# A change to a kernel

A Trainium2 kernel in Tile. Each change is traced through the code before it is run; then its result is given, and at the end why.

## The inputs

From the reference program:

~~~python
D_MODEL = 1024
BATCH = 1
SEQ = 2048
DEPTH = 2
N_MEM = 256
N_MIXERS = 2
N_A = (DEPTH + 1) // 2
N_B = DEPTH // 2
MIX_WIDTH = D_MODEL
MEM_HEADS = 4
MEM_HEAD_DIM = MIX_WIDTH // 4 // MEM_HEADS
MEM_WIDTH = MEM_HEADS * MEM_HEAD_DIM
MIXER_WIDTH = MIX_WIDTH - MEM_WIDTH
GLA_HEADS = 4
GLA_DV = MIXER_WIDTH // GLA_HEADS
GLA_DK = GLA_DV // 2
GLA_HK = GLA_HEADS * GLA_DK
GLA_GATE_RANK = 16
GLA_GATE_TAU = 16.0
GLA_CHUNK = 64
GLA_IN = 2 * GLA_HK + MIXER_WIDTH + GLA_GATE_RANK + MEM_WIDTH + MIX_WIDTH
DIL_GROUPS = ((128, 1), (512, 4), (2048, 16))
DIL_HEADS = 6
DIL_HEAD_DIM = MIXER_WIDTH // DIL_HEADS
DIL_IN = len(DIL_GROUPS) * 3 * MIXER_WIDTH + MEM_WIDTH + MIX_WIDTH
ROPE_THETA = 500000.0
ROPE_DIM = DIL_HEAD_DIM // 4
NORM_EPS = 1e-6
kernel_name = "hybrid_gla_dilated_memxattn"
_drawn_inputs = setup_inputs
def setup_inputs(seed: int = 0) -> dict:
    key = jax.random.key(seed)
    ks = jax.random.split(key, 16)
    f32 = jnp.float32
    nrm = lambda k, shape, scale: jax.random.normal(k, shape, f32) * scale
    return {
        "x": nrm(ks[0], (BATCH, SEQ, D_MODEL), 1.0),
        "mem": nrm(ks[1], (BATCH, N_MEM, D_MODEL), 1.0),
        "mem_norm_w": 1.0 + nrm(ks[2], (D_MODEL,), 0.02),
        "norm_w": 1.0 + nrm(ks[3], (DEPTH, D_MODEL), 0.02),
        "w_memkv": nrm(ks[4], (DEPTH, D_MODEL, 2 * MEM_WIDTH), D_MODEL ** -0.5),
        "w_out": nrm(ks[5], (DEPTH, MIX_WIDTH, D_MODEL), MIX_WIDTH ** -0.5),
        "w_in_a": nrm(ks[6], (N_A, D_MODEL, GLA_IN), D_MODEL ** -0.5),
        "w_gate_up": nrm(ks[7], (N_A, GLA_GATE_RANK, GLA_HK), GLA_GATE_RANK ** -0.5),
        "b_gate": nrm(ks[8], (N_A, GLA_HK), 0.1),
        "gla_norm_w": 1.0 + nrm(ks[9], (N_A, GLA_DV), 0.02),
        "w_in_b": nrm(ks[10], (N_B, D_MODEL, DIL_IN), D_MODEL ** -0.5),
        "final_norm_w": 1.0 + nrm(ks[11], (D_MODEL,), 0.02),
    }
def setup_inputs(seed=0):
    import zlib
    import numpy as np
    out = dict(_drawn_inputs(seed))
    spreads = {}
    factors = {'mem_norm_w': 8.0,
     'norm_w': 3.057,
     'b_gate': 2.872,
     'gla_norm_w': 5.984,
     'final_norm_w': 2.829}
    for name, (base, spread) in spreads.items():
        noise = np.random.default_rng([zlib.crc32(name.encode()), seed]).standard_normal(out[name].shape)
        drawn = base * np.exp(spread * noise) if base else spread * noise
        out[name] = __import__('jax').numpy.asarray(drawn.astype(out[name].dtype))
    for name, factor in factors.items():
        out[name] = (out[name] * factor).astype(out[name].dtype)
    return out
~~~

## The kernel

This version passes the check below. Parts that the changes do not touch are left out, as marked.

~~~python
import math
from contextlib import ExitStack
import concourse.bass as bass
import concourse.tile as tile
from concourse import mybir
F32 = mybir.dt.float32
F32R = mybir.dt.float32r
F16 = mybir.dt.float16
BF16 = mybir.dt.bfloat16
I32 = mybir.dt.int32
AF = mybir.ActivationFunctionType
ALU = mybir.AluOpType
AX = mybir.AxisListType
P = 128
T = 2048
D = 1024
KT = 8
NB = 16
# ... lines 19 to 23 left out
SQ = 2.0 ** -16
SP = 2.0 ** 14
LSP = math.log(SP)
# ... lines 27 to 29 left out
def trunk(ctx, tc, a, out):
    nc = tc.nc
    PE, V, A, G, SY = nc.tensor, nc.vector, nc.scalar, nc.gpsimd, nc.sync
    uid = [0]
    def tl(pool, shape, dt, tag):
        uid[0] += 1
        return pool.tile(shape, dt, name=f"{tag}_{uid[0]}", tag=tag)
    def pool(name, bufs=1, side="left", space=None):
        kw = {"space": space} if space is not None else {"side": side}
        return tc.tile_pool(name=name, bufs=bufs, **kw)
    PS = bass.MemoryType.PSUM
    ps_mm = ctx.enter_context(pool("ps_mm", 2, space=PS))
    ps_tr = ctx.enter_context(pool("ps_tr", 2, space=PS))
# ... lines 43 to 47 left out
    sp = ctx.enter_context(pool("small", 4))
    stg = ctx.enter_context(pool("stg", 1))
# ... lines 50 to 56 left out
    ident = cload("ident", [P, P])
# ... lines 58 to 63 left out
    def col(n=1):
        ncol[0] += n
        return cols[:, ncol[0] - n:ncol[0]]
# ... lines 67 to 74 left out
    def bcast_row(ap, n):
        return bass.AP(tensor=ap.tensor, offset=ap.offset, ap=[[0, P], [1, n]])
    def pow2(dst_s, dst_inv, src, lo, target):
        e = tl(sp, [P, 1], F32, "p2e")
        V.tensor_scalar(out=e, in0=src, scalar1=lo, scalar2=None, op0=ALU.max)
        V.tensor_scalar(out=e.bitcast(I32), in0=e.bitcast(I32), scalar1=0x7F800000,
                        scalar2=None, op0=ALU.bitwise_and)
        V.tensor_scalar(out=dst_inv, in0=e, scalar1=1.0 / target, scalar2=None, op0=ALU.mult)
# ... lines 83 to 87 left out
    def norm_scale(raw, junk, cps, dve_sq=False):
# ... lines 89 to 97 left out
        V.tensor_tensor(out=rb, in0=rm[:, 0:1], in1=rm[:, 1:2], op=ALU.add)
        tot = bank(cps)[:, 0:1]
        PE.matmul(tot, ones, rb, start=True, stop=True)
        s = tl(sp, [P, 1], F32, "ws")
        A.activation(out=s, in_=tot, func=AF.Ln, bias=tiny)
        A.activation(out=s, in_=s, func=AF.Exp, scale=-0.5, bias=lscale)
        V.tensor_scalar(out=s.bitcast(I32), in0=s.bitcast(I32), scalar1=0x7F800000, scalar2=None,
                        op0=ALU.bitwise_and)
        inv = col()
# ... lines 107 to 109 left out
        raw = tl(staging, [P, KT, n], F32, tag)
        for c0, ap in srcs:
# ... lines 112 to 115 left out
        s, inv = norm_scale(raw, [wt[:, 1, 4 * i:4 * i + 4, :].bitcast(BF16) for i in range(2)], cps, dve_sq)
# ... lines 117 to 127 left out
    def rstd_of(ss, n, dim):
        t = tl(sp, [P, n], F32, f"rs{n}")
        A.activation(out=t, in_=ss, func=AF.Ln, scale=1.0 / dim, bias=eps)
        A.activation(out=t, in_=t, func=AF.Exp, scale=-0.5)
        return t
    def rowss(x, junkp):
        j = tl(junkp, [P, D], BF16, "e")
        ss = tl(sp, [P, 1], F32, "ss")
        A.activation(out=j, in_=x, func=AF.Square, accum_out=ss)
# ... lines 137 to 146 left out
        hi, lo = fl[:, :n], fl[:, n:2 * n]
        A.activation(out=hi, in_=src, func=AF.Copy)
# ... lines 149 to 152 left out
    def mm3(o, sh, sl, mh, ml, first, last):
        PE.matmul(o, sh, mh, start=first, stop=False)
        PE.matmul(o, sh, ml, start=False, stop=False)
        PE.matmul(o, sl, mh, start=False, stop=last)
# ... lines 157 to 196 left out
        sc = col()
        V.tensor_scalar(out=sc, in0=iq, scalar1=invs[0], scalar2=0.125 / SQ, op0=ALU.mult, op1=ALU.mult)
        ov = col()
# ... lines 200 to 204 left out
        A.activation(out=q2[:, :, 0, :], in_=tv, func=AF.Copy, scale=SQ)
        V.scalar_tensor_tensor(out=q2[:, :, 1, :], in0=tv, scalar=SQ, in1=q2[:, :, 0, :], op0=ALU.mult,
                               op1=ALU.subtract)
# ... lines 208 to 216 left out
        kk, kl, vm, sc, nsc, ov = mem
        den = tl(sp, [P, 4], F32, "mden")
        mx = tl(sp, [P, 4], F32, "mmx")
        ps = []
# ... lines 221 to 239 left out
        kk, kl, vm, sc, nsc, ov = mem
        ps, den = sd
# ... lines 242 to 255 left out
        V.tensor_scalar(out=den, in0=den, scalar1=ov, scalar2=None, op0=ALU.mult)
        A.activation(out=om, in_=o[:, 256:512], func=AF.Copy)
        V.tensor_tensor(out=om, in0=o[:, 0:256], in1=om, op=ALU.add)
        omv = om.rearrange("p (h d) -> p h d", h=4)
        V.tensor_tensor(out=omv, in0=omv, in1=den.unsqueeze(2).to_broadcast([P, 4, 64]), op=ALU.mult)
    def silu(ps, n, inv, neg, dst, wk, etag="e"):
        e = tl(wk, [P, 512], F32, etag)
        for c0 in range(0, n, 512 if len(inv) == 1 else 256):
            j = c0 // 256
            w = min(n, 512) if len(inv) == 1 else 256
            V.tensor_scalar(out=e[:, c0:c0 + w], in0=ps[:, c0:c0 + w], scalar1=neg[j], scalar2=87.0,
                            op0=ALU.mult, op1=ALU.min)
        A.activation(out=e[:, :n], in_=e[:, :n], func=AF.Exp)
        A.activation(out=e[:, :n], in_=e[:, :n], func=AF.Ln, bias=one1)
        A.activation(out=e[:, :n], in_=e[:, :n], func=AF.Exp, scale=-1.0)
        for c0 in range(0, n, 512 if len(inv) == 1 else 256):
            j = c0 // 256
            w = min(n, 512) if len(inv) == 1 else 256
            V.scalar_tensor_tensor(out=dst[:, c0:c0 + w], in0=ps[:, c0:c0 + w], scalar=inv[j],
                                   in1=e[:, c0:c0 + w], op0=ALU.mult, op1=ALU.mult)
    def neg_of(inv):
        t = col()
        V.tensor_scalar(out=t, in0=inv, scalar1=-1.0, scalar2=None, op0=ALU.mult)
        return t
# ... lines 280 to 282 left out
    x1_d = tl(dram, [T, D], F32, "x1d")
    o_d = [[tl(dram, [P, T], F32, f"od{h}_{g}") for g in range(3)] for h in range(6)]
    st_d = [tl(dram, [2, 3, T], F32, f"std{h}") for h in range(6)]
    f_d = [tl(dram, [4, 3, 512], F32, f"fd{h}") for h in range(6)]
# ... lines 287 to 290 left out
    sg_d = {h: tl(dram, [P, T], F32, f"sgd{h}") for h in range(8)}
    qm_d = [tl(dram, [P, 4, 512], F16, f"qmd{c}") for c in range(4)]
    br_d = [tl(dram, [P, 4, KT, P], F32, f"brd{c}") for c in range(4)]
    pa_ctx = ctx.enter_context(ExitStack())
    wp = pa_ctx.enter_context(pool("wpa", 5))
# ... lines 296 to 298 left out
    def norm_w_scaled(i, p_, apply=True):
# ... lines 300 to 302 left out
        V.tensor_reduce(out=m, in_=nwb, axis=AX.X, op=ALU.max, apply_absolute_value=True)
        s = tl(sp, [P, 1], F32, "ws")
        inv = col()
# ... lines 306 to 310 left out
        V.tensor_scalar(out=nwb, in0=nwb, scalar1=s, scalar2=None, op0=ALU.mult)
        return nwb, inv
    with ExitStack() as c1:
# ... lines 314 to 322 left out
        def lw1(c0, n, spool, tag="stg"):
# ... lines 324 to 363 left out
        V.tensor_reduce(out=bmix, in_=gnw, axis=AX.X, op=ALU.max, apply_absolute_value=True)
        wgu = tl(k0, [96, 384], F32R, "wgu")
        A.activation(out=wgu, in_=wraw, func=AF.Copy)
        V.tensor_tensor(out=wgu[64:96, :], in0=wraw[64:96, :], in1=wgu[64:96, :].bitcast(F32),
                        op=ALU.subtract)
# ... lines 369 to 523 left out
        for b in range(NB):
# ... lines 525 to 551 left out
            if 2 <= b < 7:
                c0 = 1552 if b == 2 else 1808 + (b - 3) * 256
                w2.append(load_w256(w_in_a[:, c0:c0 + 256], invh0, wp, stg if b % 2 else sga))
    ch = ctx.enter_context(ExitStack())
    h2p = ch.enter_context(pool("h2p", 1, "right"))
    h2T = tl(h2p, [P, 2, KT, T], F16, "h2T")
    with ExitStack() as c2:
# ... lines 559 to 565 left out
        V.tensor_scalar(out=bmix, in0=bmix, scalar1=14.0, scalar2=None, op0=ALU.mult)
        bv = tl(sp, [P, 1], F32, "rm")
        V.tensor_scalar(out=bv, in0=kvi[0][1], scalar1=2.0 ** 14, scalar2=None, op0=ALU.mult)
        V.tensor_tensor(out=bmix, in0=bv, in1=bmix, op=ALU.max)
# ... lines 570 to 578 left out
        def a2_gate(hT):
            sg = tl(k1, [P, D], F32, "sg")
# ... lines 581 to 589 left out
            st = tl(sp, [P, 1], F32, "stok")
            it = tl(sp, [P, 1], F32, "itok")
            pow2(st, it, gm, 2.0 ** -40, 2.0 ** 14)
            return sg, st, it
        def a2_branch(b, om, sg, st):
            og = tl(k2, [P, 768], F32, "og")
# ... lines 596 to 601 left out
            def emit(k0, k1_, t):
                hi = bT[:, 0, k0:k1_, :].rearrange("p k n -> p (k n)")
# ... lines 604 to 608 left out
        def a2_out(b, bT, it):
            cj = tl(sp, [P, 4], F32, "cj")
            V.tensor_scalar(out=cj, in0=iwo, scalar1=it, scalar2=None, op0=ALU.mult)
            xt = tl(k1, [P, D], F32, "x")
            SY.dma_start(xt, x[b * P:(b + 1) * P, :])
            for gh in range(2):
                po = bank((ps_o, ps_x)[gh])
                for j in range(2):
                    jj = gh * 2 + j
# ... lines 618 to 623 left out
        def a2_h2(b, xt):
# ... lines 625 to 627 left out
            def emit(k0, k1_, t):
                tv = t.rearrange("p (k n) -> p k n", n=P)
                hi = h2T[:, 0, k0:k1_, b * P:(b + 1) * P]
# ... lines 631 to 644 left out
        gt = a2_gate(hT)
        xt = None
        for b in range(NB):
            bT = a2_branch(b, om, gt[0], gt[1])
            it = gt[2]
            if b + 1 < NB:
                hT, om = a2_q(b + 1)
                gt = a2_gate(hT)
# ... lines 653 to 655 left out
            xt = xo
# ... lines 657 to 659 left out
    def mm_bank():
        turn[0] += 1
        return bank(ps_x if turn[0] % 3 == 0 else ps_mm)
# ... lines 663 to 666 left out
    def gdst(t, g, c):
        if g == 0:
            return t[:, c * 512:(c + 1) * 512]
        f = GROUPS[g][0]
        n = 512 // f
        return t.rearrange("p (f l) -> p f l", f=f)[:, :, c * n:(c + 1) * n]
    c3 = ctx.enter_context(ExitStack())
    wp = c3.enter_context(pool("wpb", 6))
    fsc = {}
    def wbase(u):
        return u[1] * 2304 + u[0] * 256
    def pair_raw(c0s):
        raw = tl(stg, [P, KT, 256], F32, "stg")
        for j, c0 in enumerate(c0s):
            v = w_in_b[:, c0:c0 + P].rearrange("(k p) n -> p k n", p=P)
            for k0 in (0, 4):
                SY.dma_start(raw[:, k0:k0 + 4, j * P:(j + 1) * P], v[:, k0:k0 + 4, :])
        return dict(raw=raw, w=[])
    def pair_norm(d, cps, common=False):
        raw = d["raw"]
        d["w"] = [tl(wp, [P, 2, KT, P], F16, "w") for _ in range(2)]
        rm = tl(sp, [P, 2], F32, "rm")
        for j in range(2):
            A.activation(out=d["w"][j][:, 1].bitcast(BF16), in_=raw[:, :, j * P:(j + 1) * P], func=AF.Square,
                         accum_out=rm[:, j:j + 1])
        n = 1 if common else 2
        rb = tl(sp, [P, n], BF16, f"rb{n}")
        if common:
            V.tensor_tensor(out=rb, in0=rm[:, 0:1], in1=rm[:, 1:2], op=ALU.add)
        else:
            V.tensor_copy(rb, rm)
        tot = bank(cps)[:, 0:n]
        PE.matmul(tot, ones, rb, start=True, stop=True)
        s = tl(sp, [P, n], F32, f"ws{n}")
        A.activation(out=s, in_=tot, func=AF.Ln, bias=tiny)
        A.activation(out=s, in_=s, func=AF.Exp, scale=-0.5, bias=lscale)
        V.tensor_scalar(out=s.bitcast(I32), in0=s.bitcast(I32), scalar1=0x7F800000, scalar2=None,
                        op0=ALU.bitwise_and)
        inv = col(n)
        V.reciprocal(inv, s)
        V.tensor_scalar(out=inv, in0=inv, scalar1=invh1, scalar2=None, op0=ALU.mult)
        d["s"] = [s[:, j * (n - 1):j * (n - 1) + 1] for j in range(2)]
        d["inv"] = [inv[:, j * (n - 1):j * (n - 1) + 1] for j in range(2)]
    def pair_split(d, j):
        w, r = d["w"][j], d["raw"][:, :, j * P:(j + 1) * P]
        A.activation(out=w[:, 0], in_=r, func=AF.Copy, scale=d["s"][j])
        V.scalar_tensor_tensor(out=w[:, 1], in0=r, scalar=d["s"][j], in1=w[:, 0], op0=ALU.mult, op1=ALU.subtract)
    def proj_t(w, c):
        t = mm_bank()
        cs = slice(c * 512, (c + 1) * 512)
# ... lines 717 to 727 stand in the diff
        cv.enter_context(tc.manual_schedule(engines={mybir.EngineType.PE}))
        mc = cv.enter_context(pool("mc", 1))
        mk = cv.enter_context(pool("mk", 1))
        qk_ = cv.enter_context(pool("qkp", 2))
        c2p = cv.enter_context(pool("c2p", 11))
        vv_ = cv.enter_context(pool("vv", 3))
        svp = cv.enter_context(pool("svp", 1))
        H = T // 2
        Ss = {n: tl(svp, [P, 2, 4, H], F16, n) for n in ("S1", "S2", "S4")}
        def c2(shape=(512,)):
            return tl(c2p, [P, *shape], F32, "c2")
        def quad(i, k, hl, ts):
            return h2T[:, hl, 4 * k:4 * k + 4, i * H + ts.start:i * H + ts.stop]
        def sums(ts):
            n = ts.stop - ts.start
            def f32(i, k, eng):
                t = c2((4, n))
                eng.tensor_tensor(out=t, in0=quad(i, k, 0, ts), in1=quad(i, k, 1, ts), op=ALU.add)
                return t
            def split(t, hi, lo, eng):
                A.activation(out=hi, in_=t, func=AF.Copy)
                eng.tensor_tensor(out=lo, in0=t, in1=hi, op=ALU.subtract)
            x21 = f32(1, 0, G)
            s = f32(1, 1, V)
            V.tensor_tensor(out=s, in0=s, in1=x21, op=ALU.add)
# ... lines 753 to 762 left out
        def set_raw(c0):
            raw = tl(stg, [P, KT, 256], F32, "stg")
            v = w_in_b[:, c0:c0 + 256].rearrange("(k p) n -> p k n", p=P)
            for k0 in (0, 4):
                SY.dma_start(raw[:, k0:k0 + 4, :], v[:, k0:k0 + 4, :])
            src = {f"B{r + 1}{q + 1}": raw[:, 4 * r:4 * r + 4, q * P:(q + 1) * P] for r in range(2) for q in range(2)}
            return dict(raw=raw, src=src, w={}, at=0)
        def set_norm(d, cps):
            j = tl(c2p, [P, 4, 256], BF16, "c2")
            d["s"], d["inv"] = norm_scale(d["raw"], [j, j], cps)
            V.tensor_tensor(out=d["inv"], in0=d["inv"], in1=invh1, op=ALU.mult)
        def set_diff(d, n):
            x, y = {"T1": ("B12", "B11"), "T2": ("B22", "T1"), "T3": ("B22", "B12"), "T4": ("B21", "T2")}[n]
            d["src"][n] = c2((4, P))
            G.tensor_tensor(out=d["src"][n], in0=d["src"][x], in1=d["src"][y], op=ALU.subtract)
        def set_split(d):
            n = COMBOS[d["at"]]
            if d["at"] % 2 == 0:
                d["t"] = tl(wp, [P, 2, 2, 4, P], F16, "w")
            w = d["t"][:, d["at"] % 2]
            d["w"][n] = w
            d["at"] += 1
            A.activation(out=w[:, 0], in_=d["src"][n], func=AF.Copy, scale=d["s"])
            V.scalar_tensor_tensor(out=w[:, 1], in0=d["src"][n], scalar=d["s"], in1=w[:, 0], op0=ALU.mult,
                                   op1=ALU.subtract)
        def sblock(w, cc, sc, side, done):
            ts = slice(cc * 512, (cc + 1) * 512)
            ops = {"A11": (0, 0), "A12": (0, 1), "A22": (1, 1), "S3": (1, 0)}
            def product(i, an):
                o = mm_bank()
                wt = w[COMBOS[i]]
                hi, lo = (quad(*ops[an], x, ts) if an in ops else Ss[an][:, x, :, ts] for x in range(2))
# ... lines 795 to 822 left out
        def out_v(u, h, c, t):
            g = u[1]
            vh = tl(vv_, [P, 2, 512], F16, "vh")
            hi, lo = fold(vh[:, 0], g), fold(vh[:, 1], g)
# ... lines 827 to 846 left out
        def out_q(c, pr, t):
# ... lines 848 to 854 left out
            SY.dma_start(qm_d[c][:, 2 * pr:2 * pr + 2], qv)
        onats, qms, sds, msg = {}, {}, {}, {}
        def mem_q(p_):
            if p_ < NB:
                qms[p_] = tl(qk_, [P, 512], F16, "qmT")
                SY.dma_start(qms[p_].rearrange("p (j n) -> p j n", j=4),
                             qm_d[p_ // 4][:, :, (p_ % 4) * P:(p_ % 4 + 1) * P])
        def mem_a(p_):
            sds[p_] = mem_scores(mem1, qms.pop(p_), mk, ("mp", "mpt"), ((mk, "mh0"), (mk, "mh1")))
        def mem_b(p_):
            if p_ % 4 == 0:
                onats[p_ // 4] = [tl(mk, [P, 2, 256], F32, f"om{x}") for x in range(2)]
            mem_pv(mem1, sds.pop(p_), onats[p_ // 4][(p_ % 4) // 2][:, p_ % 2, :], ps_o)
        def mem_gate(c):
            msg[c] = [c2(), c2()]
            for pr in range(2):
                SY.dma_start(msg[c][pr], sg_d[6 + pr][:, c * 512:(c + 1) * 512])
        def mem_out(c):
            for pr in range(2):
                sg = msg[c][pr]
                t2 = bank(ps_tr)
                for p_ in range(4):
                    PE.transpose(t2[:, p_ * P:(p_ + 1) * P],
                                 onats[c][p_ // 2][:, p_ % 2, pr * P:(pr + 1) * P], ident)
# ... lines 879 to 885 stand in the diff
        for j in range(2):
            pair_split(wq, j)
        mem1 = load_mem(1, mc, kvi[1], wq["inv"][0], True)
        cur = set_raw(sets[0][2])
        for n, c in enumerate((2, 0, 1, 3)):
            for pr in range(2):
# ... lines 892 to 961 stand in the diff
    masks = {}
    for nm, n in (("mw", 256), ("mf", P)):
        masks[nm] = tl(cb, [P, n], F32, nm)
        SY.dma_start(masks[nm], a[nm])
    rope = [tl(cb, [P, T // 2], F32, f"rope{x}") for x in range(2)]
    for x in range(2):
        for q in range(2):
# ... lines 969 to 977 stand in the diff
        vt = tl(vp, [P, 4, 2, 4, P], F16, "v")
        SY.dma_start(vt, v_d[u[0], u[1], i])
        return vt
    def rope_pair(ts, c, g, dsts):
        r0 = 64 * (c // 2)
        rt = [rope[x][r0:r0 + 64, (c % 2) * 512:(c % 2 + 1) * 512] for x in range(2)]
        X = tl(bk, [P, 512], F32, "rx")[r0:r0 + 64, :]
        W = tl(bk, [P, 512], F32, "rw")[r0:r0 + 64, :]
        for j in range(2):
            A.activation(out=X[32 * j:32 * j + 32, :], in_=ts[j][0:32, :], func=AF.Copy)
        V.stream_shuffle(W, X, SWAP)
        G.tensor_tensor(out=W, in0=W, in1=rt[1], op=ALU.mult)
        V.tensor_tensor(out=X, in0=X, in1=rt[0], op=ALU.mult)
        for j in range(2):
            V.tensor_tensor(out=ts[j][0:32, :], in0=X[32 * j:32 * j + 32, :], in1=W[32 * j:32 * j + 32, :], op=ALU.add)
        for j in range(2):
            hi = gdst(dsts[j][:, 0, :], g, c)
            A.activation(out=hi, in_=perm(ts[j], g), func=AF.Copy, scale=SQ)
            V.scalar_tensor_tensor(out=gdst(dsts[j][:, 1, :], g, c), in0=perm(ts[j], g), scalar=SQ, in1=hi,
                                   op0=ALU.mult, op1=ALU.subtract)
    def att_scores(hd, step):
# ... lines 999 to 1006 stand in the diff
        ws = []
        at = 0
        slots = []
        for jj, j in enumerate(js):
            w = 2 if j % nb > 0 else 1
            ws.append(w)
            o = s[:, at:at + w * P]
            qs = slice(j * P, (j + 1) * P)
            ks = slice((j + 1 - w) * P, (j + 1) * P)
            mm3(o, q[:, 0, qs], q[:, 1, qs], k_[:, 0, ks], k_[:, 1, ks], True, True)
            slots += [(jj, hf, at // P + hf) for hf in range(w)]
            at += w * P
        at = 0
        for jj, w in enumerate(ws):
            V.tensor_tensor_reduce(out=pm[:, at:at + w * P], in0=s[:, at:at + w * P],
# ... lines 1022 to 1034 stand in the diff
            kb = js[jj] - ws[jj] + 1 + hf
            if ws == [2, 2] and sl == 2:
                runs[-1][2] += 1
            else:
                runs.append([kb, sl, 1, js[jj] % 4])
        if len(runs) == 3 and ws == [2, 2]:
            runs = [runs[0], runs[2], runs[1]]
        hd["pv"][step] = (pth, ptl, runs)
    def att_pv(hd, step):
        u, vt = hd["u"], hd["v"]
        pth, ptl, runs = hd["pv"].pop(step)
        j2 = step % 2
        if j2 == 0:
            hd["ob"] = bank(ps_o)
        ob = hd["ob"]
        for r_, (kb, sl, n, j) in enumerate(runs):
            x, y = (kb // 4, kb % 4) if u[1] == 0 else (kb % 4, kb // 4)
            cs = slice(sl * P, (sl + n) * P)
            mm3(ob[:, j * P:(j + n) * P], vt[:, x, 0, y], vt[:, x, 1, y], pth[:, cs], ptl[:, cs],
# ... lines 1054 to 1089 stand in the diff
            V.tensor_tensor(out=nm[:, g, :], in0=mn, in1=nm[:, g, :], op=ALU.subtract)
        A.activation(out=nm, in_=nm, func=AF.Exp)
        V.tensor_tensor(out=dn, in0=dn, in1=nm, op=ALU.mult)
        V.tensor_tensor(out=mn, in0=dn[:, 0, :], in1=dn[:, 1, :], op=ALU.add)
# ... lines 1094 to 1251 stand in the diff
    c = {}
    c["ident"] = np.eye(P, dtype=f)
    i = np.arange(P)
    c["tri"] = (((i[:, None] >= 64) & (i[:, None] <= i[None, :])).astype(f)
                - ((i[:, None] < 64) & (i[:, None] > i[None, :])).astype(f)) / f(16)
    c["rev"] = (i[:, None] > i[None, :]).astype(f) / f(16)
    c["ind"] = ((i[:, None] // 64) <= np.arange(2)[None, :]).astype(f) / f(16)
    c["cmask"] = (i[:, None] <= i[None, :]).astype(np.int32)
    half = 16
    inv = f(500000.0) ** (-np.arange(half, dtype=f) / f(half))
    tok = np.arange(T)
    ang = tok.astype(f)[None, :] * inv[:, None]
    co, si = np.cos(ang), np.sin(ang)
    tab = np.concatenate([co, co, -si, si], axis=0)
    c["rope"] = np.concatenate([tab[:, :T // 2], tab[:, T // 2:]], axis=0).astype(f)
# ... lines 1267 to 1272 left out
_INS = {
    "x": (T, D), "mem": (NMEM, D), "mem_norm_w": (D,), "norm_w": (2, D), "w_memkv": (2, D, 512),
    "w_out": (2, D, D), "w_in_a": (D, 2832), "w_gate_up": (16, 384), "b_gate": (1, 384),
# ... lines 1276 to 1293 left out
~~~

## The check

Each version is built for the chip and then run in the instruction-level simulator with its race detector on. The run must end, and the outputs must be finite and agree with the reference within bounds. A version can fail by a data race, a semaphore race, a deadlock, NaN or inf, wrong values, a read of memory that it has not written, or a refusal by the build. The simulator fills memory that was never written with NaN and refuses most reads of bytes that still belong to an earlier tile. Tile gives a tile its slot at its first write; tiles of one tag take their slots in the order in which the code first writes them, while other ready work may be reordered; a deadlock over slots is found when the kernel is built. The race detector takes semaphore waits and drains, with what follows from them, as order. Queue order serves between TensorE's matmuls and transposes, except in the row-tile case below; on another engine it does not order a compute instruction's write after an earlier compute instruction's read, whatever the distance. It also counts as data races, when nothing orders them, two engines on one PSUM bank and 32-partition quadrant, reads included; two matmuls from different row tiles of one tiling mode into one bank and quadrant; and two Pool instructions in which different Q7 cores both read or both write the same 16 partitions, the cores being counted from each operand's start partition. A wait on an engine's compute instruction covers its earlier compute instructions. Most reads of SBUF or PSUM bytes last written under another tensor's name are refused, padding included.

## Change 1, to the kernel above

~~~diff
--- before.py
+++ after.py
@@ -717,11 +717,9 @@
         for k in range(KT):
             mm3(t, w[:, 0, k], w[:, 1, k], h2T[:, 0, k, cs], h2T[:, 1, k, cs], k == 0, k == KT - 1)
         return t
-    units = [(hp, g) for hp in range(3) for g in range(3)]
-    heads = [(u, i) for u in units for i in range(2)]
+    heads = [((h // 2, g), h % 2) for h in range(6) for g in (2, 1, 0)]
+    GATE2 = [7680, 7680 + P]
     def head_cols(n):
-        if n == len(heads):
-            return [7680, 7680 + P]
         u, i = heads[n]
         return [wbase(u) + i * P, wbase(u) + 768 + i * P]
     with ExitStack() as cv:
@@ -879,7 +877,7 @@
                 V.tensor_tensor(out=sg, in0=t2, in1=sg, op=ALU.mult)
                 SY.dma_start(br_d[c][:, :, 6 + pr, :], sg.rearrange("p (n t) -> p n t", n=4))
         sets = [("g", 6, 7936)]
-        sets += [("v", (hp, g), wbase((hp, g)) + 1536) for hp in range(3) for g in range(3)]
+        sets += [("v", (hp, g), wbase((hp, g)) + 1536) for hp in range(3) for g in (2, 1, 0)]
         sets += [("g", 0, 7168), ("g", 2, 7424)]
         wq = pair_raw([6912, 7040])
         pair_norm(wq, ps_g, True)
@@ -892,70 +890,69 @@
                 out_q(c, pr, proj_t(wq["w"][pr], c))
                 for x in (((), (0, 1)), ((2,), (3,)))[n][pr] if n < 2 else ():
                     sums(slice(x * P, (x + 1) * P))
-                if n == 1 and pr == 1:
+                if n == 2 and pr == 0:
                     set_norm(cur, ps_g)
-                if n == 2:
-                    for x in (("T1", "T2") if pr == 0 else ("T3", "T4")):
+                if n == 2 and pr == 1:
+                    for x in ("T1", "T2", "T3", "T4"):
                         set_diff(cur, x)
-                    for x in range(3 + pr):
+                    set_split(cur)
+                    set_split(cur)
+                if n == 3:
+                    for x in range(2 + pr):
                         set_split(cur)
+        nxt = set_raw(sets[1][2])
         for x in range(4, 8):
             sums(slice(x * P, (x + 1) * P))
         mem_q(0)
-        nxt = None
+        after = None
         for n, (kind, key, c0) in enumerate(sets):
             if kind == "v":
                 fsc[key] = col()
                 V.tensor_scalar(out=fsc[key], in0=cur["inv"], scalar1=1.0 / SQ, scalar2=None, op0=ALU.mult)
             end = n + 1 == len(sets)
             for cc in range(2):
-                at = n * 2 + cc
-                p_ = at - 1
+                p_ = n * 2 + cc - 1
                 def side(i):
-                    if cc == 0:
-                        if i == 0:
-                            nx[0] = pair_raw(head_cols(0)) if end else set_raw(sets[n + 1][2])
-                        elif i == 4:
-                            (pair_norm if end else set_norm)(nx[0], ps_tr)
-                        elif i == 6 and not end:
-                            set_diff(nx[0], "T1")
-                            set_diff(nx[0], "T2")
-                    elif end:
-                        if i in (1, 3):
-                            pair_split(nx[0], i // 2)
-                    else:
-                        if i == 0:
-                            set_diff(nx[0], "T3")
-                        if i == 2:
-                            set_diff(nx[0], "T4")
-                        if i < 5:
-                            set_split(nx[0])
-                        if i in (2, 4):
-                            set_split(nx[0])
-                    if i == 2:
+                    if cc == 0 and i == 3:
+                        (pair_norm if end else set_norm)(nxt, ps_tr)
+                    if not end:
+                        if cc == 0 and i in (4, 6):
+                            set_diff(nxt, ("T1", "T2")[i // 2 - 2])
+                        if cc == 1:
+                            if i in (0, 2):
+                                set_diff(nxt, ("T3", "T4")[i // 2])
+                            if i < 5:
+                                set_split(nxt)
+                            if i in (1, 3):
+                                set_split(nxt)
+                            if i == 4:
+                                nx[0] = set_raw(sets[n + 2][2]) if n + 2 < len(sets) else pair_raw(GATE2)
+                    elif cc == 0 and i in (5, 6):
+                        pair_split(nxt, i - 5)
+                    elif cc == 1 and i == 0:
+                        nx[0] = pair_raw(head_cols(0))
+                    if i == 4:
                         if 0 <= p_ - 1 < NB:
                             mem_b(p_ - 1)
-                    if i == 3 and 0 <= p_ - 1 < NB and (p_ - 1) % 4 == 3:
-                        mem_gate((p_ - 1) // 4)
-                    if i == 5:
-                        if 0 <= p_ < NB:
-                            mem_a(p_)
-                            mem_q(p_ + 1)
-                    if i == 6 and 0 <= p_ - 1 < NB and (p_ - 1) % 4 == 3:
-                        mem_out((p_ - 1) // 4)
-                nx = [nxt]
+                            if p_ % 4 == 0:
+                                mem_gate(p_ // 4 - 1)
+                    if i == 5 and 0 <= p_ < NB:
+                        mem_a(p_)
+                        mem_q(p_ + 1)
+                    if i == 1 and 1 < p_ < NB + 2 and p_ % 4 == 1:
+                        mem_out(p_ // 4 - 1)
+                nx = [None]
                 def done(h, c, t):
                     if kind == "v":
                         out_v(key, h, c, t)
                     else:
                         out_gate(key + h, c, t)
                 sblock(cur["w"], cc, cur["inv"] if kind == "g" else SQ, side, done)
-                nxt = nx[0]
                 if end:
                     for hl in range(2):
                         SY.dma_start(h2T[:, hl, 0:4, H + cc * 512:H + (cc + 1) * 512],
                                      a21_d[:, hl, :, cc * 512:(cc + 1) * 512])
-            cur = nxt
+            cur, nxt = nxt, nx[0]
     c4 = c3.enter_context(ExitStack())
     c4.enter_context(tc.manual_schedule(engines={mybir.EngineType.PE}))
     cb = c4.enter_context(pool("cb", 1))
@@ -969,9 +966,9 @@
             for y in range(2):
                 SY.dma_start(rope[x][64 * q + 32 * y:64 * q + 32 * y + 32, :], a["rope"][64 * q + 32 * x:64 * q + 32 * x + 32, :])
     gk = c4.enter_context(pool("gk", 1))
-    pk = c4.enter_context(pool("pk", 3))
+    pk = c4.enter_context(pool("pk", 4))
     vp = c4.enter_context(pool("vp", 2))
-    bk = c4.enter_context(pool("bk", 2))
+    bk = c4.enter_context(pool("bk", 1))
     qp = c4.enter_context(pool("qp", 2))
     def load_v(n):
         u, i = heads[n]
@@ -999,8 +996,13 @@
         u = hd["u"]
         nph, nb = GROUPS[u[1]]
         q, k_ = hd["qk"]
-        st, sc, nsc = hd["st"], hd["sc"], hd["nsc"]
+        sc, nsc = hd["sc"], hd["nsc"]
         js = [step * 2, step * 2 + 1]
+        ns = hd["ns"]
+        if js[0] % ns == 0:
+            hd["st"][js[0] // ns] = tl(sp, [P, 2 * ns], F32, f"st{ns}")
+        st = hd["st"][js[0] // ns]
+        jc = js[0] % ns
         s = bank(ps_g)
         mx = tl(sp, [P, 2], F32, "mx")
         pm = tl(pk, [P, 512], F32, "pm")
@@ -1022,13 +1024,13 @@
                                    in1=masks["mw" if w == 2 else "mf"], scale=1.0,
                                    scalar=NEG, op0=ALU.add, op1=ALU.max, accum_out=mx[:, jj:jj + 1])
             at += w * P
-        V.tensor_scalar(out=st[:, js[0]:js[0] + 2], in0=mx, scalar1=nsc, scalar2=LSP, op0=ALU.mult, op1=ALU.add)
+        V.tensor_scalar(out=st[:, jc:jc + 2], in0=mx, scalar1=nsc, scalar2=LSP, op0=ALU.mult, op1=ALU.add)
         at = 0
         for jj, j in enumerate(js):
             p_ = pm[:, at:at + ws[jj] * P]
             at += ws[jj] * P
-            A.activation(out=p_, in_=p_, func=AF.Exp, scale=sc, bias=st[:, j:j + 1],
-                         accum_out=st[:, 16 + j:17 + j])
+            A.activation(out=p_, in_=p_, func=AF.Exp, scale=sc, bias=st[:, jc + jj:jc + jj + 1],
+                         accum_out=st[:, ns + jc + jj:ns + jc + jj + 1])
         pth, ptl = split_P(pm[:, :at], at, tl(pk, [P, 2, 512], F16, "ph"), tl(pk, [P, 8, P], F16, "pt"))
         runs = []
         for jj, hf, sl in slots:
@@ -1054,36 +1056,42 @@
                 j2 == 0 and r_ == 0, j2 == 1 and r_ == len(runs) - 1)
         if j2 == 1:
             j4 = step // 2
-            osb = tl(gk, [P, 512], F32, "osb")
+            osb = tl(*((bk, [P, 512], F32, "rw") if hd["ns"] < 16 and j4 % 2 else (gk, [P, 512], F32, "osb")))
             V.tensor_copy(osb, ob)
-            SY.dma_start(o_d[hd["h"]][u[1]][:, j4 * 512:(j4 + 1) * 512], osb)
-    def att_stats(hd):
-        u, h = hd["u"], hd["h"]
+            if hd["ns"] == 16:
+                SY.dma_start(o_d[hd["h"]][u[1]][:, j4 * 512:(j4 + 1) * 512], osb)
+            else:
+                hd["osb"][j4] = osb
+    def att_stats(hd, x):
+        u, h, ns = hd["u"], hd["h"], hd["ns"]
         g = u[1]
         nph, nb = GROUPS[g]
         t = bank(ps_tr)
-        PE.transpose(t[:32, :P], hd["st"], ident)
-        stT = tl(gk, [32, P], F32, "stT")
+        PE.transpose(t[:2 * ns, :P], hd["st"][x], ident)
+        stT = tl(gk, [32, P], F32, "stT")[0:2 * ns, :]
         n = 16 // nph
-        V.tensor_copy(stT.rearrange("p (r l) -> p r l", r=n), t[:32, :P].rearrange("p (l r) -> p r l", r=n))
+        V.tensor_copy(stT.rearrange("p (r l) -> p r l", r=n), t[:2 * ns, :P].rearrange("p (l r) -> p r l", r=n))
         for s_ in range(2):
-            rows = stT[s_ * 16:(s_ + 1) * 16, :].rearrange("p (r l) -> p r l", r=n)
+            rows = stT[s_ * ns:(s_ + 1) * ns, :].rearrange("p (r l) -> p r l", r=n)
             dv = st_d[h][s_, g, :].rearrange("(r f b l) -> f b r l", r=n, f=nph, b=nb)
-            for p_ in range(nph if g == 1 else 1):
-                if g == 0:
-                    SY.dma_start(dv[0], rows)
-                elif g == 1:
+            if g == 0:
+                SY.dma_start(dv[0][x * ns:(x + 1) * ns], rows)
+            elif g == 1:
+                for p_ in range(nph):
                     SY.dma_start(dv[p_], rows[p_ * 4:(p_ + 1) * 4])
-                else:
-                    SY.dma_start(st_d[h][s_, g, :].rearrange("(q l) -> q l", q=16),
-                                 stT[s_ * 16:(s_ + 1) * 16, :])
-    def gate_prep(hp):
-        nm = tl(gk, [32, 3, P], F32, "nm")
-        dn = tl(gk, [32, 3, P], F32, "dn")
-        for i in range(2):
-            for s_, t in ((0, nm), (1, dn)):
-                SY.dma_start(t[i * 16:(i + 1) * 16], st_d[hp * 2 + i][s_].rearrange("g (q l) -> q g l", q=16))
-        mn = tl(gk, [32, P], F32, "mn")
+            else:
+                SY.dma_start(st_d[h][s_, g, :].rearrange("(q l) -> q l", q=16), stT[s_ * 16:(s_ + 1) * 16, :])
+    def prep_load(h, c=None):
+        n = P if c is None else 32
+        l0 = 0 if c is None else 32 * c
+        nm = tl(gk, [16, 3, P], F32, "nm")[:, :, 0:n]
+        dn = tl(gk, [16, 3, P], F32, "dn")[:, :, 0:n]
+        for s_, t in ((0, nm), (1, dn)):
+            SY.dma_start(t, st_d[h][s_].rearrange("g (q l) -> q g l", q=16)[:, :, l0:l0 + n])
+        return h, c, n, nm, dn
+    def prep_mix(d):
+        h, c, n, nm, dn = d
+        mn = tl(gk, [16, P], F32, "mn")[:, 0:n]
         V.tensor_tensor(out=mn, in0=nm[:, 0, :], in1=nm[:, 1, :], op=ALU.min)
         V.tensor_tensor(out=mn, in0=mn, in1=nm[:, 2, :], op=ALU.min)
         for g in range(3):
@@ -1094,158 +1102,233 @@
         V.tensor_tensor(out=mn, in0=mn, in1=dn[:, 2, :], op=ALU.add)
         V.reciprocal(mn, mn)
         for g in range(3):
-            V.scalar_tensor_tensor(out=nm[:, g, :], in0=nm[:, g, :], scalar=fsc[hp, g][0:32, :], in1=mn,
+            V.scalar_tensor_tensor(out=nm[:, g, :], in0=nm[:, g, :], scalar=fsc[h // 2, g][0:16, :], in1=mn,
                                    op0=ALU.mult, op1=ALU.mult)
-        for i in range(2):
-            fv = f_d[hp * 2 + i].rearrange("c g (q l) -> g q c l", q=16)
-            for g in range(3):
-                SY.dma_start(fv[g], nm[i * 16:(i + 1) * 16, g, :].rearrange("q (c l) -> q c l", c=4))
-    def item_load(hp, c, i):
-        h = hp * 2 + i
+        fv = f_d[h].rearrange("c g (q l) -> g q c l", q=16)
+        for g in range(3):
+            if c is None:
+                SY.dma_start(fv[g], nm[:, g, :].rearrange("q (c l) -> q c l", c=4))
+            else:
+                SY.dma_start(fv[g][:, c], nm[:, g, :])
+    def item_og(h, c, osb=None):
         cs = slice(c * 512, (c + 1) * 512)
         sg = tl(bk, [P, 512], F32, "sg")
         SY.dma_start(sg, sg_d[h][:, cs])
+        og = tl(gk, [P, 3, 512], F32, "og")
+        if h < 5:
+            SY.dma_start(og[:, 0, :], o_d[h][0][:, cs])
+        SY.dma_start(og[:, 1, :].rearrange("p (f l) -> p f l", f=4), gdst(o_d[h][1], 1, c))
+        SY.dma_start(og[:, 2, :].rearrange("p (f l) -> p f l", f=16), gdst(o_d[h][2], 2, c))
+        return h, c, sg, og
+    def item_fb(h, c):
         fb = tl(gk, [P, 3, 16, 32], F32, "fb")
         src = f_d[h][c, 0, :]
         SY.dma_start(fb.rearrange("p g q l -> p (g q l)"),
                      bass.AP(tensor=src.tensor, offset=src.offset, ap=[[0, P], [1, 1536]]))
-        og = tl(gk, [P, 3, 512], F32, "og")
-        SY.dma_start(og[:, 0, :], o_d[h][0][:, cs])
-        SY.dma_start(og[:, 1, :].rearrange("p (f l) -> p f l", f=4), gdst(o_d[h][1], 1, c))
-        SY.dma_start(og[:, 2, :].rearrange("p (f l) -> p f l", f=16), gdst(o_d[h][2], 2, c))
-        return c, h, sg, fb, og
-    def item_mix(it):
-        c, h, sg, fb, og = it
+        return fb
+    def item_mix(it, fb, osb=None):
+        h, c, sg, og = it
+        o0 = og[:, 0, :] if osb is None else osb
         G.tensor_tensor(out=fb[:, 2], in0=og[:, 2, :].rearrange("p (q l) -> p q l", q=16),
                         in1=fb[:, 2], op=ALU.mult)
-        V.tensor_tensor(out=fb[:, 0], in0=og[:, 0, :].rearrange("p (l q) -> p q l", q=16),
+        V.tensor_tensor(out=fb[:, 0], in0=o0.rearrange("p (l q) -> p q l", q=16),
                         in1=fb[:, 0], op=ALU.mult)
         f1v = fb[:, 1].rearrange("p (r f) l -> p r f l", f=4)
         G.tensor_tensor(out=f1v, in0=og[:, 1, :].rearrange("p (f l r) -> p r f l", f=4, r=4),
                         in1=f1v, op=ALU.mult)
         acc = fb[:, 0]
+        V.tensor_tensor(out=acc, in0=acc, in1=fb[:, 2], op=ALU.add)
         V.tensor_tensor(out=acc, in0=acc, in1=fb[:, 1], op=ALU.add)
-        V.tensor_tensor(out=acc, in0=acc, in1=fb[:, 2], op=ALU.add)
         sv = sg.rearrange("p (l q) -> p q l", q=16)
         V.tensor_tensor(out=sv, in0=acc, in1=sv, op=ALU.mult)
         SY.dma_start(br_d[c][:, :, h, :], sg.rearrange("p (n t) -> p n t", n=4))
     NH = len(heads)
-    hds = {}
-    wcur = {0: nxt}
-    live = {}
-    pend = []
-    for s in range(8 * NH + 12):
+    NS = 8 * NH
+    hds, live = {}, {}
+    wg2, wn = cur, nxt
+    gneg2 = [neg_of(wg2["inv"][j]) for j in range(2)]
+    def gate_silu(t, h, c):
+        sg = tl(bk, [P, 512], F32, "sg")
+        silu(t, 512, [wg2["inv"][h - 4]], [gneg2[h - 4]], sg, bk, "rx")
+        SY.dma_start(sg_d[h][:, c * 512:(c + 1) * 512], sg)
+    def scores(at):
+        att_scores(hds[at // 8], at % 8)
+    def pv(at):
+        att_pv(hds[at // 8], at % 8)
+        if at % 8 == 7 and at // 8 % 3 < 2:
+            att_stats(hds.pop(at // 8), 0)
+    for c in range(4):
+        gate_silu(proj_t(wg2["w"][0], c), 4, c)
+        if c == 1:
+            pair_norm(wn, ps_tr)
+        if c > 1:
+            pair_split(wn, c - 2)
+    preps, items = {}, {}
+    wcur = wn
+    for s in range(NS):
         n, e = divmod(s, 8)
-        at = s - 10
-        if 0 <= at < 8 * NH:
-            att_scores(hds[at // 8], at % 8)
-        at = s - 12
-        if 0 <= at < 8 * NH:
-            att_pv(hds[at // 8], at % 8)
-            if at % 8 == 7:
-                att_stats(hds.pop(at // 8))
-        if n < NH:
-            u, i = heads[n]
-            d = wcur[n]
-            if e == 0:
-                sc = col()
-                V.tensor_scalar(out=sc, in0=d["inv"][0], scalar1=d["inv"][1],
-                                scalar2=(128.0 ** -0.5) / (SQ * SQ), op0=ALU.mult, op1=ALU.mult)
-                hds[n] = dict(u=u, h=u[0] * 2 + i, sc=sc, nsc=neg_of(sc), pv={},
-                              st=tl(sp, [P, 32], F32, "st"),
-                              qk=[tl(qp, [P, 2, T], F16, nm) for nm in ("q", "k")])
-                wcur[n + 1] = pair_raw(head_cols(n + 1))
-            live[e % 2] = proj_t(d["w"][e % 2], e // 2)
-            if e % 2 == 1:
-                rope_pair([live[0], live[1]], e // 2, u[1], hds[n]["qk"])
+        if s >= 10:
+            scores(s - 10)
+        if s >= 13:
+            pv(s - 13)
+        u, i = heads[n]
+        if e == 0:
+            d = wcur
+            sc = col()
+            V.tensor_scalar(out=sc, in0=d["inv"][0], scalar1=d["inv"][1],
+                            scalar2=(128.0 ** -0.5) / (SQ * SQ), op0=ALU.mult, op1=ALU.mult)
+            hds[n] = dict(u=u, h=u[0] * 2 + i, sc=sc, nsc=neg_of(sc), pv={}, st={}, osb={},
+                          ns=16 if n + 1 < NH else 4, qk=[tl(qp, [P, 2, T], F16, nm) for nm in ("q", "k")])
+            if n + 1 < NH:
+                wcur = pair_raw(head_cols(n + 1))
+        live[e % 2] = proj_t(d["w"][e % 2], e // 2)
+        if e % 2 == 1:
+            rope_pair([live[0], live[1]], e // 2, u[1], hds[n]["qk"])
+        if n + 1 < NH:
             if e == 2:
-                pair_norm(wcur[n + 1], ps_tr)
+                pair_norm(wcur, ps_tr)
             elif e in (4, 5):
-                pair_split(wcur[n + 1], e - 4)
-        elif n == NH:
-            d = wcur[n]
-            t = proj_t(d["w"][e % 2], e // 2)
-            sg = tl(bk, [P, 512], F32, "sg")
-            if e == 0:
-                gneg2 = [neg_of(d["inv"][j]) for j in range(2)]
-            silu(t, 512, [d["inv"][e % 2]], [gneg2[e % 2]], sg, bk, "rx")
-            SY.dma_start(sg_d[4 + e % 2][:, e // 2 * 512:(e // 2 + 1) * 512], sg)
-        if e == 5 and n < NH:
+                pair_split(wcur, e - 4)
+        if e == 6:
             hds[n]["v"] = load_v(n)
-        for hp, s0 in ((0, 61), (1, 109)):
-            if s == s0:
-                gate_prep(hp)
-            x = s - s0 - 3
-            if 0 <= x < 32 and x % 4 == 0:
-                pend.append(item_load(hp, x // 8, x // 4 % 2))
-            if 2 <= x < 34 and x % 4 == 2:
-                item_mix(pend.pop(0))
-    gate_prep(2)
-    for it in range(8):
-        item_mix(item_load(2, it // 2, it % 2))
-    c4.close()
-    ch.close()
-    wr = c3.enter_context(pool("wr", 1))
-    gk = c3.enter_context(pool("gk2", 1))
-    def load_wo(j, raw, whl):
-        cs = slice(j % 2 * 256, j % 2 * 256 + 256)
-        hi, lo = whl[0][:, :, cs], whl[1][:, :, cs]
-        SY.dma_start(raw, a["w_out"][1, :, j * 256:(j + 1) * 256].rearrange("(k p) n -> p k n", p=P))
+        h, x = divmod(s - 35, 24)
+        if 0 <= h < 5:
+            step = 4 if h < 4 else 2
+            if x == 0:
+                att_stats(hds[3 * h + 2], 0)
+                preps[h] = prep_load(h)
+            if x == 1:
+                prep_mix(preps.pop(h))
+            y, z = divmod(x - 5, step)
+            if 0 <= y < 4 and z == 0:
+                item_mix(*items.pop(y))
+            y, z = divmod(x - 3, step)
+            if 0 <= y < 4 and z == 0:
+                items[y] = (item_og(h, y), item_fb(h, y))
+    WSH = [P, 4, 256]
+    def wo_raw(j, t):
+        SY.dma_start(t, a["w_out"][1, :, j * 256:(j + 1) * 256].rearrange("(k p) n -> p k n", p=P))
+        return t
+    def wo_split(raw, hi, lo):
         A.activation(out=hi, in_=raw, func=AF.Copy)
         V.tensor_tensor(out=lo, in0=raw, in1=hi.bitcast(F32), op=ALU.subtract)
-    WSH = [P, KT, 256]
-    WS2 = [P, KT, 512]
-    wo2 = [(tl(wr, WS2, F32R, "wh0"), tl(wr, WS2, F32R, "wl0"))]
-    load_wo(0, tl(stg, WSH, F32, "stg"), wo2[0])
-    load_wo(1, tl(stg, WSH, F32, "stg"), wo2[0])
-    with ExitStack() as c5:
-        x1v = x1_d.rearrange("(b p) d -> b p d", p=P)
-        ov = out.rearrange("(b p) d -> b p d", p=P)
-        def load_b(p_):
-            bx = tl(fp, [P, 2, D], F32, "w")
-            br = bx[:, 0, :].rearrange("p (k n) -> p k n", k=KT)
-            SY.dma_start(br, br_d[p_ // 4][:, p_ % 4])
-            SY.dma_start(bx[:, 1, :], x1v[p_])
-            bhl = tl(fp, [P, 2, KT, P], F32R, "w")
-            bh, bl = bhl[:, 0], bhl[:, 1]
-            A.activation(out=bh, in_=br, func=AF.Copy)
-            V.tensor_tensor(out=bl, in0=br, in1=bh.bitcast(F32), op=ALU.subtract)
-            return bx[:, 1, :], bh, bl
-        REGP = [(slice(0, 512), 0), (slice(512, 1024), 1)]
-        LASTP = [(slice(0, 512), 0), (slice(512, 768), 1), (slice(768, 1024), 2)]
-        fp = c5.enter_context(pool("fp", 4))
-        nxt = load_b(0)
-        f0 = c5.enter_context(pool("f0", 1, "right"))
-        wo2.append((tl(f0, WS2, F32R, "wh2"), tl(f0, WS2, F32R, "wl2")))
-        for j in (2, 3):
-            load_wo(j, tl(f0, WSH, F32, f"raw{j}"), wo2[1])
-        fw = tl(f0, [P, D], F32, "fw")
-        SY.dma_start(fw, bcast_row(a["final_norm_w"], D))
-        for p_ in range(NB):
-            xt, bh, bl = nxt
-            if p_ + 1 < NB:
-                nxt = load_b(p_ + 1)
-            end = p_ == NB - 1
-            ss = tl(sp, [P, 4], F32, "ss4")
-            e = tl(gk, [P, D], BF16, "e")
-            for cs, ps in (LASTP if end else REGP):
+    last = hds[NH - 1]
+    gt = {}
+    def gate_half(x):
+        c, hf = divmod(x, 2)
+        if hf == 0:
+            gt[c] = mm_bank()
+        w = wg2["w"][1]
+        cs = slice(c * 512, (c + 1) * 512)
+        for k in range(4 * hf, 4 * hf + 4):
+            mm3(gt[c], w[:, 0, k], w[:, 1, k], h2T[:, 0, k, cs], h2T[:, 1, k, cs], k == 0, k == KT - 1)
+        if hf == 1:
+            gate_silu(gt.pop(c), 5, c)
+    raws = {0: wo_raw(0, tl(stg, [P, KT, 256], F32, "stg"))}
+    wo0 = [tl(wp, WSH, F32R, "w") for _ in range(4)]
+    its, fbs, pre = {}, {}, {}
+    for x in range(14):
+        if x < 10:
+            scores(NS - 10 + x)
+        if x < 13:
+            pv(NS - 13 + x)
+        if x < 8:
+            gate_half(x)
+        c, odd = divmod(x - 4, 2)
+        if 0 <= c < 4:
+            if not odd:
+                att_stats(last, c)
+                pre[c] = prep_load(5, c)
+                its[c] = item_og(5, c)
+            else:
+                prep_mix(pre.pop(c))
+                fbs[c] = item_fb(5, c)
+        c, odd = divmod(x - 6, 2)
+        if 0 <= c < 4 and not odd:
+            item_mix(its.pop(c), fbs.pop(c), last["osb"].pop(c))
+        if x in (1, 2):
+            kh = x - 1
+            wo_split(raws[0][:, 4 * kh:4 * kh + 4], wo0[kh], wo0[2 + kh])
+        if x == 2:
+            raws[1] = wo_raw(1, tl(stg, [P, KT, 256], F32, "stg"))
+            wo1 = [tl(qp, [P, KT, 256], F32R, nm) for nm in ("q", "k")]
+        if x in (5, 6):
+            ks = slice(4 * (x - 5), 4 * (x - 4))
+            wo_split(raws[1][:, ks], wo1[0][:, ks], wo1[1][:, ks])
+        if x == 5:
+            raws[2] = wo_raw(2, tl(vp, [P, KT, 256], F32, "v"))
+        if x == 6:
+            raws[3] = wo_raw(3, tl(stg, [P, KT, 256], F32, "stg"))
+        if x == 7:
+            ch.close()
+            f0 = c4.enter_context(pool("f0", 1, "right"))
+            fp = c4.enter_context(pool("fp", 2, "right"))
+            wo2 = [tl(f0, [P, KT, 512], F32R, nm) for nm in ("wh2", "wl2")]
+            x1v = x1_d.rearrange("(b p) d -> b p d", p=P)
+            ov = out.rearrange("(b p) d -> b p d", p=P)
+            fw = tl(wp, [P, D], F32, "w")
+            SY.dma_start(fw, bcast_row(a["final_norm_w"], D))
+            def load_b(p_):
+                bx = tl(fp, [P, 2, D], F32, "bx")
+                br = bx[:, 0, :].rearrange("p (k n) -> p k n", k=KT)
+                SY.dma_start(br, br_d[p_ // 4][:, p_ % 4])
+                SY.dma_start(bx[:, 1, :], x1v[p_])
+                bhl = tl(fp, [P, 2, KT, P], F32R, "bhl")
+                A.activation(out=bhl[:, 0], in_=br, func=AF.Copy)
+                V.tensor_tensor(out=bhl[:, 1], in0=br, in1=bhl[:, 0].bitcast(F32), op=ALU.subtract)
+                return dict(x=bx[:, 1, :], b=bhl, ss=tl(sp, [P, 4], F32, "ss4"), n=0,
+                            e=tl(pk, [P, D], BF16, "pm"))
+            def wcol(k, lo, c0, n):
+                if c0 < 256:
+                    return wo0[2 * lo + k // 4][:, k % 4, c0:c0 + n]
+                if c0 < 512:
+                    return wo1[lo][:, k, c0 - 256:c0 - 256 + n]
+                return wo2[lo][:, k, c0 - 512:c0 - 512 + n]
+            def f_mm(d, parts):
                 t = mm_bank()
-                n = cs.stop - cs.start
-                wh, wl = wo2[cs.start // 512]
-                o0 = cs.start % 512
-                for k in range(KT):
-                    mm3(t[:, :n], bh[:, k, :], bl[:, k, :], wh[:, k, o0:o0 + n], wl[:, k, o0:o0 + n],
-                        k == 0, k == KT - 1)
-                V.tensor_tensor(out=xt[:, cs], in0=t[:, :n], in1=xt[:, cs], op=ALU.add)
-                A.activation(out=e[:, cs], in_=xt[:, cs], func=AF.Square, accum_out=ss[:, ps:ps + 1])
-            tot = tl(sp, [P, 1], F32, "ss")
-            V.tensor_reduce(out=tot, in_=ss[:, :ps + 1], axis=AX.X, op=ALU.add)
-            r = rstd_of(tot, 1, D)
-            for c0 in range(0, D, 512 if end else D):
-                cs = slice(c0, c0 + (512 if end else D))
-                V.scalar_tensor_tensor(out=xt[:, cs], in0=xt[:, cs], scalar=r, in1=fw[:, cs], op0=ALU.mult,
-                                       op1=ALU.mult)
-                SY.dma_start(ov[p_][:, cs], xt[:, cs])
+                lo_, hi_ = parts[0][0], parts[-1][0] + parts[-1][1]
+                for c0, n in parts:
+                    o = t[:, c0 - lo_:c0 - lo_ + n]
+                    for k in range(KT):
+                        mm3(o, d["b"][:, 0, k], d["b"][:, 1, k], wcol(k, 0, c0, n), wcol(k, 1, c0, n),
+                            k == 0, k == KT - 1)
+                cs = slice(lo_, hi_)
+                V.tensor_tensor(out=d["x"][:, cs], in0=t[:, :hi_ - lo_], in1=d["x"][:, cs], op=ALU.add)
+                A.activation(out=d["e"][:, cs], in_=d["x"][:, cs], func=AF.Square,
+                             accum_out=d["ss"][:, d["n"]:d["n"] + 1])
+                d["n"] += 1
+            def f_end(p_, d, w):
+                tot = tl(sp, [P, 1], F32, "ss")
+                V.tensor_reduce(out=tot, in_=d["ss"][:, :d["n"]], axis=AX.X, op=ALU.add)
+                r = rstd_of(tot, 1, D)
+                xt = d["x"]
+                for c0 in range(0, D, w):
+                    cs = slice(c0, c0 + w)
+                    V.scalar_tensor_tensor(out=xt[:, cs], in0=xt[:, cs], scalar=r, in1=fw[:, cs], op0=ALU.mult,
+                                           op1=ALU.mult)
+                    SY.dma_start(ov[p_][:, cs], xt[:, cs])
+            P1, P2 = [(0, 256), (256, 256)], [(512, 512)]
+            fs = {}
+        if x in (8, 9):
+            fs[x - 8] = load_b(x - 8)
+        if x in (9, 10, 11, 12):
+            j, kh = divmod(x - 9, 2)
+            ks = slice(4 * kh, 4 * kh + 4)
+            wo_split(raws[2 + j][:, ks], *(w[:, ks, j * 256:(j + 1) * 256] for w in wo2))
+        if x in (10, 11):
+            f_mm(fs[x - 10], P1)
+    for p_ in range(NB):
+        d = fs.pop(p_)
+        if p_ > 1:
+            f_mm(d, P1)
+        if p_ + 1 < NB and p_ > 0:
+            fs[p_ + 1] = load_b(p_ + 1)
+        if p_ + 1 < NB:
+            f_mm(d, P2)
+        else:
+            f_mm(d, [(512, 256)])
+            f_mm(d, [(768, 256)])
+        f_end(p_, d, D if p_ + 1 < NB else 512)
 def _constants():
     import numpy as np
     f = np.float32
~~~

### Trace

1. Hunks in order.
- `heads` becomes `(h // 2, g), h % 2` with g in 2, 1, 0. `GATE2` replaces the `n == len(heads)` case.
- The v entries of `sets` are reordered the same way.
- The set pipeline moves: `set_raw` runs one set earlier (tag `stg`), and norm, diff, split, `mem_b`, `mem_gate` and `mem_out` get new indices (tags `w`, `c2`, `om*`).
- `pk` goes from 3 to 4 and `bk` from 2 to 1.
- `st` becomes `st16`, or `st4` for the last head. `att_stats(hd, x)` is partial.
- `osb` alternates between `gk` and `bk`/`rw` for the last head.
- `gate_prep` and `item_load` become `prep_load`, `prep_mix`, `item_og` and `item_fb`.
- The main loop is rewritten, pv lag 3. A 14-trip tail overlaps the gate, head 5 mixing and output weights. `ch.close()` moves into the tail.

2. Set pipeline, `stg` (one slot). Does an early `set_raw` overtake readers of the old raw? The first set splits 2 at n=2, pr=1, then 2 and 3 at n=3. That is 7, the old 3+4. `nxt = set_raw(sets[1][2])` follows. Inside, cc=1 splits 1, 2, 1, 2, 1 at i=0..4, again 7, and `set_raw(sets[n + 2][2])` comes after the last. Closed by code order.

3. Can a split use a T that is not yet in `src`? At i=1 indices 1 and 2 are split before T4. The old first set split indices 0..2 before T3 and T4, so those need neither. Index 3 is split at i=2, after `set_diff` T4.

4. `w` (6 slots, 4 KiB). A set holds 4 tiles. The next set's tiles start at i=0, 1, 3, 4, where the old starts were 0, 2, 3, 4. The two spare slots serve the first two, and the later two wait as before. In the last set `pair_norm` takes 2 beside 4, making 6.

5. Memory attention. `mem_b(p_-1)` is at i=4 and `mem_gate(p_//4-1)` at p_=4, 8, 12, 16. `mem_out` is at p_=5, 9, 13, 17, i=1. `om*` for the next group is first written at p_=5, i=4, after that `mem_out`. The two `c2` gate tiles now live into i=1 of the next block. No `set_norm` or diff takes `c2` there, since those start at i=3. The sblock lines are left out, so the total is not formed. `nx[0]` of cc=1 survives to `cur, nxt = nxt, nx[0]`; the end gives GATE2 as `cur` and head 0 raw as `nxt`.

6. Main loop, h=0. Heads 0, 1, 2 are g=2, 1, 0. Head 2 step 7 is scored at s=33. `att_stats(hds[2], 0)` comes at s=35, when `st` is full, although pv of step 7 is at s=36. Does `item_og` read `o_d[0][0]` too early? The first load is at x=3, s=38. Closed. Heads 0 and 1 ran their stats at s=20 and 28. For h=4, s=131..143, loads are at x=3, 5, 7, 9 and mixes at 5, 7, 9, 11, each mix before the next load of the single `og`, `fb` and `sg`.

7. q/k with 2 slots: rope of head n+2 starts at s=8n+17, after scores step 7 of head n in that trip. v: loaded at s=8n+6; head n-2's pv ended at s=8n+4. `pm`, `ph` and `pt` have 4 slots against lag 3. Space: `pk` gains 6 KiB (three 2 KiB tags) and `bk` loses 6 KiB (`rx`, `rw`, `sg`). `st4` adds about 128 bytes.

8. Last head, partial stats, ns=4. Scores steps 2c and 2c+1 run at x=2+2c and 3+2c; `att_stats(last, c)` runs at 4+2c. The transpose gives 8 rows, biases in 0..3 and sums in 4..7. `dv[0][4c:4c+4]` has position r*128 + b*8 + l, thus l in 32c..32c+32 for each q=r. `prep_load` reads `[:, :, 32c:32c+32]`, exactly the bytes written. Groups 1 and 2 of head 5 are complete: head 16 step 7 has its pv, output and stats at x=4, before `prep_load(5, 0)`. `fv[g][:, c]` is [16, 32], as is `nm[:, g, :]`. `item_fb` reads row c only.

9. `osb`: pv of the last head's steps 0 and 1 is at x=5, 6, so `osb[0]` exists at x=6 before `item_mix`, then 8, 10, 12. `og[:, 0, :]` is unwritten for h=5, but `o0` is `osb`. No NaN read.

10. Does `sg` with one slot deadlock in the tail? First writes run: silu c=1 (x=3), og 0 (x=4), silu c=2 (x=5), og 1 (x=6), silu c=3 (x=7), og 2, og 3. Silu c=2 waits for og 0's tile, freed by mix 0 at x=6, later in code. VectorE work that is ready may go ahead, as only PE is under `manual_schedule`. Mix 0 needs `fb` 0 and pv step 1. On PE that pv precedes `gate_half(6)`, and no PE work before it waits for silu c=2. Mix 1 needs pv at x=8, mix 2 that at x=10, both before the first `f_mm`, at x=10. `sg_d[5]` c is written at x=1+2c and read at 4+2c. No cycle.

11. Weights. `wo0` takes 4 `w` slots at x=1, 2 beside `wg2["w"][1]`, and `fw` is the sixth. `wo1` takes q/k of head 16, last scored at x=1. Raw 2 takes head 16's v, finished at x=4. `wcol` maps 0-255 to `wo0`, 256-511 to `wo1` and the rest to `wo2`, matching the splits; `wo2` is filled by x=12, before the first `P2`.

12. `ch.close()` at x=7 follows the last `gate_half(7)`. New right-side tiles: `f0` 2 × 16 KiB, `fp` 2 × (8+8) KiB, 65536 bytes in all; `h2T` is 2·8·2048·2 = 65536. It fits exactly.

13. `P1` puts two groups in one bank. The Trainium skill's PSUM page says `first_mm` clears bits, not data, over the bank. The first group has finished, so its columns stay. `e` in `pm` is 2 KiB, matching. `ss` columns run 0..n-1 and are reduced over `:n`. `load_b(p_+1)` follows the end of p_-1, so two `fp` slots suffice.

14. The riskiest access is the one-slot `sg` shared by gate and mix in the tail. It closes because pv producing `osb[0]` precedes `gate_half(6)` on PE and the other engines reorder. No data race or wrong index is met. Remaining doubt lies in unseen sblock tiles and slot peaks. The forecast is a pass.

Verdict before the run: it passes the check (chance of passing: 77 in 100).

### Result

The version passed the check.

## Why change 1 passed

A near version produced NaN or inf:

~~~text
NonfiniteError: brd2_102_190 has 16384 nan elements, 12.5%
~~~

From that version to this one:

~~~diff
--- before.py
+++ after.py
@@ -1156,5 +1156,5 @@
     def pv(at):
         att_pv(hds[at // 8], at % 8)
-        if at % 8 == 7 and hds[at // 8]["ns"] == 16:
+        if at % 8 == 7 and at // 8 % 3 < 2:
             att_stats(hds.pop(at // 8), 0)
     for c in range(4):
@@ -1192,17 +1192,18 @@
         if e == 6:
             hds[n]["v"] = load_v(n)
-        h, x = divmod(s - 38, 24)
+        h, x = divmod(s - 35, 24)
         if 0 <= h < 5:
-            step = 4 if h < 4 else 3
+            step = 4 if h < 4 else 2
             if x == 0:
+                att_stats(hds[3 * h + 2], 0)
                 preps[h] = prep_load(h)
             if x == 1:
                 prep_mix(preps.pop(h))
+            y, z = divmod(x - 5, step)
+            if 0 <= y < 4 and z == 0:
+                item_mix(*items.pop(y))
             y, z = divmod(x - 3, step)
             if 0 <= y < 4 and z == 0:
                 items[y] = (item_og(h, y), item_fb(h, y))
-            y, z = divmod(x - 5, step)
-            if 0 <= y < 4 and z == 0:
-                item_mix(*items.pop(y))
     WSH = [P, 4, 256]
     def wo_raw(j, t):
~~~

The easiest place to break was head 4's mixing, which must finish inside a loop that ends at `NS` = 144. With `divmod(s - 35, 24)`, h = 4 starts at s = 131 and x reaches only 12. `step = 4 if h < 4 else 2` puts the mixes at x = 5, 7, 9, 11, the last at s = 142. `item_mix(*items.pop(y))` stands before the next load, so the single `og`, `fb` and `sg` slots are read before reuse.

The near version had base 38 and step 3: x stopped at 9, while its mixes fell at x = 5, 8, 11, 14. Chunks 2 and 3 of head 4 were never mixed, so `br_d[2][:, :, 4, :]` was never written. `load_b` then read [128, 8, 128] = 131072 elements with one head of 128 × 128 = 16384 missing, 12.5%, which matches the message on `brd2`.

Starting three trips earlier needs statistics without waiting for pv: `att_stats(hds[3 * h + 2], 0)` at s = 24h + 35 follows scores step 7 at 24h + 33. `at // 8 % 3 < 2` stops pv from popping that head. The first `item_og`, at 24h + 38, follows its last pv at 24h + 36. The rule comes from the code's loop bounds and the check's NaN fill of unwritten memory.

On a chip. No chip run of this version is shown, and a pass in the simulator leaves that open.

The trace in hindsight. The forecast was right. Step 6 decided it: it gave h=4 the range s=131..143, mixes at x = 5, 7, 9, 11 (s = 136 to 142) and each mix before the next load. All four mixes fall inside the loop, where the near version lost the last two. Step 14 ranked the tail's one-slot `sg` as riskiest; the near run broke elsewhere, in head 4's schedule. The pass settles the slot order in step 10, the unformed `c2` total in step 5 and the exact 65536-byte fit in step 12. Steps 4 and 5 rested partly on the left-out `sblock` lines.

To carry over. When work trails a main loop by a fixed offset and stride, compute the last trip of its last item against the loop bound. Any item falling past the bound that no code after the loop runs is silently skipped and its DRAM region stays unwritten.
